# A change to a kernel

A Trainium2 kernel in raw Bass. Each change is traced through the code before it is run; then its result is given, and at the end why.

## The inputs

From the reference program:

~~~python
D_MODEL = 1024
BATCH = 1
SEQ = 512
DEPTH = 1
DEC_BATCH = 8
DEC_SEQ = 1
PAST_LEN = 4096
PAGE_SIZE = 128
D_MIX = D_MODEL
D_NSA = D_MIX // 2
D_CONV = D_MIX - D_NSA
HEAD_DIM = 64
N_HEADS = D_NSA // HEAD_DIM
N_KV = 2
GQ = N_HEADS // N_KV
CONV_W = 3
CMP_STRIDE = 16
CMP_RATIO = 2
CMP_LEN = CMP_STRIDE * CMP_RATIO
CMP_HIDDEN = 2 * HEAD_DIM
SLC_LEN = 64
N_SELECT = 16
WINDOW = 512
WIN_QBLOCK = 128
SLC_QBLOCK = 32
N_BUCKETS = 32
MAX_DISTANCE = 128
N_GROUPS = 4
N_EXP = 8
TOP_K = 2
D_FF = 256
ALPHA = (2 * DEPTH) ** 0.25
BETA = (8 * DEPTH) ** -0.25
NEG = -1e30
FORCE = 1e6
N_IN = D_NSA + 6 * N_KV * HEAD_DIM + 3 * N_HEADS + 3 * D_CONV
kernel_name = 'hymba_conv_nsa_hmoe_decode_step'
~~~

The reference program's inputs, by name, type and shape:

~~~text
x_prompt: float32 [1, 512, 1024]
x_sample: float32 [8, 1, 1024]
cache_kv: float32 [1, 320, 128, 4, 2, 64]
page_table: int32 [8, 32]
cache_win: float32 [1, 8, 512, 2, 2, 64]
state_conv: float32 [1, 8, 2, 512]
w_in: float32 [1, 1024, 2840]
conv_w: float32 [1, 3, 512]
pe_k: float32 [1, 32, 64]
pe_v: float32 [1, 32, 64]
w_ck1: float32 [1, 32, 64, 128]
w_ck2: float32 [1, 128, 64]
w_cv1: float32 [1, 32, 64, 128]
w_cv2: float32 [1, 128, 64]
g_nsa: float32 [1, 512]
g_conv: float32 [1, 512]
w_out: float32 [1, 1024, 1024]
ln1_g: float32 [1, 1024]
ln1_b: float32 [1, 1024]
w_rg: float32 [1, 1024, 4]
b_rg: float32 [1, 4]
w_re: float32 [1, 1024, 32]
b_re: float32 [1, 32]
w_eg: float32 [1, 4, 8, 1024, 256]
w_eu: float32 [1, 4, 8, 1024, 256]
w_ed: float32 [1, 4, 8, 256, 1024]
ln2_g: float32 [1, 1024]
ln2_b: float32 [1, 1024]
rel_bias: float32 [32, 8]
~~~

## The kernel

This version passes the check below. Parts that the changes do not touch are left out, as marked.

~~~python
from contextlib import ExitStack
import math
import numpy as np
import concourse.bass as bass
from concourse import mybir
F32 = mybir.dt.float32
I32 = mybir.dt.int32
U32 = mybir.dt.uint32
ACT = mybir.ActivationFunctionType
ALU = mybir.AluOpType
AX = mybir.AxisListType.X
ds = bass.ds
# ... lines 13 to 18 left out
QT = SEQ // P
TT = QT + 1
HD, NKV, GQ = 64, 2, 4
NH = NKV * GQ
# ... lines 23 to 38 left out
EX = NG * NE
# ... lines 40 to 48 left out
CAP = 96
PASSES = -(-TOK // CAP)
SLOTS = PASSES * EX
# ... lines 52 to 66 left out
def constants():
# ... lines 68 to 77 left out
    c["sel_b"] = (k == 2 * b + g // GQ).reshape(16, -1)
# ... lines 79 to 92 left out
    c["slot_iota"] = np.tile(np.arange(SLOTS), (P, 1))
# ... lines 94 to 103 left out
class Own:
    def __init__(self, engine, sem):
        self.engine, self.sem, self.n, self.turn = engine, sem, 0, None
# ... lines 107 to 109 left out
    def settle(self):
        self.engine.wait_ge(self.sem, self.n if self.turn is None else self.turn + self.n)
    def enter(self, turn, per):
        self.turn, self.start, self.per = turn * per, self.n, per
    def leave(self, turns):
        assert self.n - self.start == self.per, (self.n - self.start, self.per)
        self.turn, self.n = None, self.start + turns * self.per
# ... lines 117 to 121 left out
def project(nc, ctx, io, psum, long, mid):
    def sb(name, shape, dt=F32):
        return ctx.enter_context(nc.sbuf_tensor(name, shape, dt))
    def sem(name):
        return ctx.enter_context(nc.semaphore(name))
# ... lines 127 to 145 left out
    pg_i = sb("pg_i", [16, 16], I32)
# ... lines 147 to 162 left out
    mt_cc, mt_cb = sem("mt_cc"), sem("mt_cb")
# ... lines 164 to 177 left out
    def _(sp):
# ... lines 179 to 181 left out
        for c in range(2):
            for g in range(NKV):
                for i in range(2):
                    col = g * GQ * HD + (2 * c + i) * HD
# ... lines 186 to 192 left out
        with sp.Fori(0, CT // 2) as pair:
            ct = pair * 2
            for s in range(2):
                sp.wait_ge(mtile, ct * 3 + 8 + 3 * s)
                for n, part in enumerate((2, 1, 0)):
                    sp.dma_start(wring[:, s, :, n * P:(n + 1) * P],
                                 w_in[:, :, ds(ct * P + O_CONV + part * DG + s * P, P)]
# ... lines 200 to 215 left out
    def _(act):
        act.dma_start(long.consts[:, :], io.c0).then_inc(consts_loaded, 16)
# ... lines 218 to 259 left out
                    act.copy(mid.xTp[par * HD:(par + 1) * HD, 2 * i + g, :, :], src).then_inc(relaid, 1)
        act.wait_ge(relaid, 8)
        with act.Fori(0, CT) as ct:
# ... lines 263 to 269 stand in the diff
        pe.wait_ge(consts_loaded, 32)
        pe.wait_ge(x_loaded, 16 * TT)
        for t in range(TT):
# ... lines 273 to 288 left out
        def small_transposes():
            pe.wait_ge(small_loaded, 16 * 8)
            for ct in range(CT):
                pe.transpose(psum[:, 6, 16 * ct:16 * ct + 16], rows_in[0:16, ct * P:(ct + 1) * P], ident[0:16, 0:16])
                pe.transpose(psum[:, 6, 64 + 3 * ct:67 + 3 * ct], small_in[0:3, ct * P:(ct + 1) * P], ident[0:3, 0:3])
# ... lines 294 to 351 left out
        with pe.Fori(0, CT // 2) as pair:
            ct = pair * 2
            for s in range(2):
                pe.wait_ge(w_loaded[s], ct * 24 + 16 * (5 + 3))
                for n, bank in enumerate((4, 0, 2)):
# ... lines 357 to 365 stand in the diff
        for ct in range(CT):
            last = pe.transpose(psum[0:10, 6, ct * P:(ct + 1) * P], ukeep[:, ct, :], ident)
        last.then_inc(misc_made, 1)
    @block.vector
    def _(dve):
# ... lines 371 to 418 left out
        for g in range(NKV):
            rows = slice(g * HD, (g + 1) * HD)
            own.did(dve.tensor_copy(long.q8[rows, :, g * GQ:(g + 1) * GQ],
# ... lines 422 to 428 left out
        own.did(dve.tensor_copy(long.kT[:, 0, :], kvT[:, 2, :]))
        own.did(dve.tensor_copy(long.kT[:, 1, :], kvT[:, 4, :]))
        dve.wait_ge(relaid, 8)
# ... lines 432 to 447 stand in the diff
            own.did(dve.tensor_scalar(acc[:, SEQ:TOK], u[:, 2 + SEQ:], taps[2], None, ALU.mult))
            own.settle()
            own.did(dve.scalar_tensor_tensor(acc[:, 0:SEQ], u[:, 1:1 + SEQ], taps[1], acc[:, 0:SEQ], ALU.mult, ALU.add))
# ... lines 451 to 454 left out
            dve.tensor_copy(ukeep[:, ds(ct, 1), :], u[:, SEQ:SEQ + 10].unsqueeze(1)).then_inc(u_made, 1)
            dve.wait_ge(u_made, ct + 1)
            dve.wait_ge(mtile, ct * 3 + 14)
            own.settle()
            z = long.zT[:, ds(ct, 1), :].rearrange("p a n -> p (a n)")
            own.did(dve.tensor_tensor(z[:, 0:HALF], psum[:, 2, 0:HALF], acc[:, 0:HALF], ALU.mult))
            dve.tensor_tensor(z[:, HALF:TOK], psum[:, 3, 0:HALF], acc[:, HALF:TOK], ALU.mult).then_inc(mt_cb, 1)
# ... lines 462 to 469 left out
def compress(nc, ctx, io, psum, long, mid):
    def sb(name, shape, dt=F32):
        return ctx.enter_context(nc.sbuf_tensor(name, shape, dt))
    def sem(name):
        return ctx.enter_context(nc.semaphore(name))
# ... lines 475 to 493 left out
    c_made, c_act, c_dve = sem("c_made"), sem("c_act"), sem("c_dve")
    h_made, h_act = sem("h_made"), sem("h_act")
    o_made, o_dve = sem("o_made"), sem("o_dve")
    b_made, b_dve = sem("b_made"), sem("b_dve")
# ... lines 498 to 505 left out
    USES = 7
# ... lines 507 to 515 left out
    PLAN = schedule()
    TICKET = {use: n for n, use in enumerate(use for s in range(9) for use in PLAN[s])}
    SOFT = {use[:2]: n for n, use in enumerate(sorted(
        (use for use in TICKET if use[2] == (0 if use[0] == "c" else 1)), key=TICKET.get))}
    @block.sync
    def _(sp):
# ... lines 522 to 526 left out
        def window(b, u, landed):
            sp.dma_start(wraw[:, u, :, :].rearrange("p t c -> p (t c)"),
                         io.cache_win[ds(b, 1)].rearrange("b (p t) c -> (b p) (t c)", t=4)
                         ).then_inc(win_loaded[u], 16)
            sp.wait_ge(win_loaded[u], landed)
            sp.dma_start(wraw[0:1, u, 0, :], io.fresh[ds(b, 1), 4 * KVW:]).then_inc(win_new[u], 16)
        for u in range(2):
            window(u, u, 16)
# ... lines 535 to 541 stand in the diff
        with pool.Fori(0, DB // 2 - 1) as pair:
            b = pair * 2
            for u in range(2):
# ... lines 545 to 548 left out
    def _(pe):
# ... lines 550 to 556 left out
        def transposes(b, unit, fills):
            u, n = unit // 2, unit % 2
            if n == 0 and 0 in fills:
                for h in range(2):
# ... lines 561 to 567 stand in the diff
                                            mid.raw[:, 2 * u + h, 2 * f + j, n * KVW:(n + 1) * KVW], ident)
# ... lines 569 to 576 stand in the diff
                                     cT[:, unit % 2, g, j, r:r + NCMP], start=r + j == 0, stop=r + j == JP)
            last.then_inc(h_made, 1)
        def output(b, s):
# ... lines 580 to 586 stand in the diff
            else:
                for h in range(2):
                    m = P if h == 0 else NCMP - P
                    last = pe.matmul(psum[0:m, 6, h * KVW + g * HD:h * KVW + (g + 1) * HD],
                                     hid[:, s % 2, h * P:h * P + m], w2[:, 1, :], start=True, stop=True)
            if g == 1:
# ... lines 593 to 599 stand in the diff
                pe.wait_ge(win_new[u], b * 8 + 16)
                for n in range(4):
                    last = pe.transpose(psum[:, 7, n * P:(n + 1) * P], wraw[:, u, n, 0:KVW], ident)
            elif (kind, i) == ("w", 1):
# ... lines 604 to 610 stand in the diff
                for n in range(4 if kind == "w" else 2):
                    m = NCMP - P if kind == "c" and n == 1 else P
                    last = pe.matmul(psum[0:m, 7, n * NH:(n + 1) * NH], sc[:, x, n * P:n * P + m],
                                     ident[0:NH, 0:NH], start=True, stop=True)
            elif kind == "w":
                for g in range(NKV):
                    for n in range(4):
                        last = pe.matmul(psum[0:HD, 7, g * GQ:(g + 1) * GQ],
# ... lines 619 to 625 stand in the diff
                        last = pe.matmul(psum[0:HD, 7, g * GQ:(g + 1) * GQ], vc[0:m, n, g * HD:(g + 1) * HD],
                                         pT[0:m, 0, n * NH + g * GQ:n * NH + (g + 1) * GQ], start=n == 0, stop=n == 1)
            last.then_inc(b_made, 1)
        with pe.Fori(0, DB // 2) as pair:
            b = pair * 2
            transposes(b, 0, range(JP))
            for s in range(8):
# ... lines 633 to 637 left out
                for kind, u, i in PLAN[s]:
                    use(b, kind, u, i)
            output(b, 7)
            for kind, u, i in PLAN[8]:
                use(b, kind, u, i)
# ... lines 643 to 654 left out
        last.then_inc(o_made, 1)
    @block.scalar
    def _(act):
        act.wait_ge(bias_read, 1)
        def rows_in(b, unit, fills):
            for f in fills:
                act.wait_ge(c_made, b * 16 + 8 * unit + f + 1)
                for g in range(NKV):
                    for j in range(2):
# ... lines 664 to 669 stand in the diff
            for s in range(8):
                if s < 6:
                    rows_in(b, s // 2 + 1, range(4 * (s % 2) + 1, 4 * (s % 2) + 4, 2))
# ... lines 673 to 676 left out
                for kind, u, i in PLAN[s] + (PLAN[8] if s == 7 else []):
                    if (kind, i) in (("c", 0), ("w", 1)):
                        x = 0 if kind == "c" else 1
                        m = NCMP if kind == "c" else WIN
                        act.wait_ge(neg_max, b * 2 + SOFT[kind, u] + 1)
# ... lines 682 to 692 left out
    def _(dve):
# ... lines 694 to 696 left out
        def rows_in(b, unit, fills):
            for f in fills:
                dve.wait_ge(c_made, b * 16 + 8 * unit + f + 1)
                for g in range(NKV):
                    for j in range(2):
                        last = dve.tensor_copy(cT[j * HD:(j + 1) * HD, unit % 2, g, f, :],
                                               psum[g * HD:(g + 1) * HD, f % 4, j * CHUNKS:(j + 1) * CHUNKS])
                last.then_inc(c_dve, 1)
        def output(b, s):
            u, n, g = s // 4, s % 4 // 2, s % 2
            if g == 1:
                dve.wait_ge(o_made, b * 2 + 2 * u + n + 1)
                if n == 0:
                    dve.tensor_copy(kc[:, 0:NCMP], psum[:, 6, 0:NCMP]).then_inc(o_dve, 1)
                else:
                    own.did(dve.tensor_copy(vc[:, 0, :], psum[:, 6, 0:KVW]))
                    dve.tensor_copy(vc[0:NCMP - P, 1, :], psum[0:NCMP - P, 6, KVW:2 * KVW]).then_inc(o_dve, 1)
        def use(b, kind, u, i):
            dve.wait_ge(b_made, b * USES + TICKET[kind, u, i] + 1)
            x = 0 if kind == "c" else 1
            if (kind, i) == ("w", 0):
                dve.tensor_copy(kwT[:, :], psum[:, 7, :]).then_inc(b_dve, 1)
            elif (kind, i) in (("c", 0), ("w", 1)):
                m = NCMP if kind == "c" else WIN
# ... lines 721 to 727 stand in the diff
                own.settle()
                dve.tensor_scalar(sc[:, x, 0:m], ex[:, x, 0:m], st[:, x, 2:3], None, ALU.mult).then_inc(prob_made, 1)
            elif (kind, i) == ("w", 2):
                dve.tensor_copy(pT[:, 1, 0:4 * NH], psum[:, 7, 0:4 * NH]).then_inc(b_dve, 1)
# ... lines 732 to 738 stand in the diff
                    own.did(dve.tensor_reduce(long.pgT[0:m, n, ds(b * 2 + 2 * u, 2)],
                                              pT[0:m, 0, n * NH:(n + 1) * NH].rearrange("p (g r) -> p g r", g=NKV),
# ... lines 741 to 746 stand in the diff
            rows_in(b, 0, range(0, JP, 2))
            for u in range(2):
                dve.tensor_copy(q8[:, u, :], long.q8[:, ds(b + u, 1), :].rearrange("p a h -> p (a h)")
                                ).then_inc(q_staged, 1)
            for s in range(8):
# ... lines 752 to 755 left out
                for kind, u, i in PLAN[s]:
                    use(b, kind, u, i)
            output(b, 7)
            for kind, u, i in PLAN[8]:
                use(b, kind, u, i)
        own.leave(DB // 2)
        dve.wait_ge(o_made, 2 * DB + 1)
        own.did(dve.tensor_copy(long.kcp[:, :], psum[:, 6, 0:PCMP]))
        own.did(dve.tensor_copy(long.vcp[:, :], psum[0:PCMP, 6, P:2 * P]))
def select(nc, ctx, io, psum, long):
    def sb(name, shape, dt=F32):
        return ctx.enter_context(nc.sbuf_tensor(name, shape, dt))
    def sem(name):
        return ctx.enter_context(nc.semaphore(name))
    R = DB * NKV
# ... lines 771 to 774 left out
    blk_i = sb("blk_i", [R, 16], I32)
    page_i = sb("page_i", [R, 16], I32)
# ... lines 777 to 782 left out
    tab_i = sb("tab_i", [DB, PAGES], I32)
# ... lines 784 to 862 left out
def attend(nc, ctx, io, psum, long):
    def sb(name, shape, dt=F32):
        return ctx.enter_context(nc.sbuf_tensor(name, shape, dt))
    def sem(name):
        return ctx.enter_context(nc.semaphore(name))
    ITEMS = NKV * QT
    RING = 4
# ... lines 870 to 879 left out
    sel_stage = sb("sel_stage", [P, RING, NKV * 8], I32)
    apart = sb("apart_d", [P, 1])
# ... lines 882 to 891 left out
    t_made, t_act, t_dve = sem("t_made"), sem("t_act"), sem("t_dve")
    o_made, o_read = sem("o_made_d"), sem("o_read_d")
    gathered = [sem(f"sel_gathered{s}") for s in range(RING)]
    fresh_in = [sem(f"sel_fresh{s}") for s in range(RING)]
    staged = sem("sel_staged")
    k_made, k_act, k_dve = sem("k_made"), sem("k_act"), sem("k_dve")
    q_staged = sem("sel_q")
    y_made, y_biased, y_max, y_exp, y_prob = sem("y_made"), sem("y_biased"), sem("y_max"), sem("y_exp"), sem("y_prob")
    p_made, p_read = sem("p_made"), sem("p_read")
    v_made, v_read = sem("v_made"), sem("v_read")
# ... lines 902 to 907 left out
    def _(sp):
        hankel = bass.AP(io.vhan.tensor, 0, [[1, P], [HCOLS, NH], [1, HW]])
        sp.dma_start(skew[:, :, :], hankel).then_inc(skew_loaded, 16)
        for b in range(RING):
# ... lines 912 to 918 stand in the diff
    @block.gpsimd
# ... lines 920 to 926 stand in the diff
                pool.tensor_tensor(apart[:, 0:1], long.consts[:, 0:1], long.consts[:, 1:2], ALU.add)
                for g in range(NKV):
                    for j in range(8):
                        m = P if j < 7 else SLC
                        pool.indirect_dma_start(
                            sel[0:m, s, g, j, :], None, io.cache_rows,
                            bass.IndirectOffsetOnAxis(ap=sel_stage[0:m, s, g * 8 + j:g * 8 + j + 1], axis=0)
# ... lines 934 to 939 stand in the diff
            for x in range(2):
                pe.matmul(psum[:, 2 * (n % 2) + x, 0:w], qs[rows, t * P:(t + 1) * P], long.kT[rows, x, 0:w],
# ... lines 942 to 944 left out
        def transposes(r, n):
            g, t, w = item(n)
            pe.wait_ge(s_exp, r * ITEMS + n + 1)
            pe.wait_ge(c_biased, r * ITEMS + min(n + 2, ITEMS))
# ... lines 949 to 951 left out
                    last = pe.transpose(psum[:, 5 + x, k * P:(k + 1) * P], pr[:, n % 2, x, k * P:(k + 1) * P], ident)
            last.then_inc(t_made, 1)
# ... lines 954 to 961 stand in the diff
                    pe.matmul(psum[:, 7, x * HD:(x + 1) * HD], prT[:, n % 2, x, k * P:(k + 1) * P],
                              long.kvtok[:, k, col:col + HD], start=k == 0, stop=k == t)
            pe.matmul(psum[:, 7, 2 * HD:3 * HD], pcT[:, n % 2, :], long.vcp[:, g * HD:(g + 1) * HD],
# ... lines 965 to 978 stand in the diff
            pe.wait_ge(gathered[s % RING], 256 * (b // RING + 1))
            pe.wait_ge(fresh_in[s % RING], 32 * (b // RING + 1))
# ... lines 981 to 990 left out
        def sample_scores(b):
# ... lines 992 to 997 left out
            pe.matmul(psum[0:NH, 5, 0:SELK - 512], q8[:, b % 2, :], ksT[:, b % 2, 512:SELK],
                      start=True, stop=True).then_inc(y_made, 1)
        def sample_values(b):
# ... lines 1001 to 1010 left out
            for g in range(NKV):
                for j in range(8):
                    m = P if j < 7 else SLC + 1
                    last = pe.matmul(psum[0:HD, 7, g * GQ:(g + 1) * GQ],
# ... lines 1015 to 1021 stand in the diff
                sample_scores(b)
            if b:
# ... lines 1024 to 1030 left out
    def _(act):
        def exps(r, n):
            g, t, w = item(n)
            act.wait_ge(s_max, r * ITEMS + n + 1)
# ... lines 1035 to 1038 left out
                           bias=st[:, n % 4, 2, 0:1], accum_out=st[:, n % 4, 2, 1:2]).then_inc(s_exp, 1)
        def rows_in(r, n):
            g, t, w = item(n)
# ... lines 1042 to 1048 stand in the diff
                rows_in(r, n)
                if n + 1 < ITEMS:
                    exps(r, n + 1)
# ... lines 1052 to 1057 left out
                act.wait_ge(y_max, b + 1)
                act.activation(sc[:, b % 2, 0:SELK], sc[:, b % 2, 0:SELK], ACT.Exp, bias=ss[:, b % 2, 0:1],
                               accum_out=ss[:, b % 2, 1:2]).then_inc(y_exp, 1)
# ... lines 1061 to 1066 stand in the diff
            s, k = r * ITEMS + n, n % 4
            dve.wait_ge(s_made, s + 1)
            dve.tensor_tensor(pc[:, n % 2, 0:PCMP], psum[:, 4, 0:PCMP], bc[:, g, t, :], ALU.add).then_inc(c_biased, 1)
# ... lines 1070 to 1080 left out
        def rows_in(r, n):
            g, t, w = item(n)
            dve.wait_ge(t_made, r * ITEMS + n + 1)
            own.did(dve.tensor_copy(pcT[:, n % 2, :], psum[0:PCMP, 4, P:2 * P]))
            dve.tensor_copy(prT[:, n % 2, 1, 0:w], psum[:, 6, 0:w]).then_inc(t_dve, 1)
        def merge(r, n):
            g, t, w = item(n)
            s, k = r * ITEMS + n, n % 4
# ... lines 1089 to 1092 left out
            own.settle()
            col = r * 3 + g * GQ * 3
            own.did(dve.tensor_tensor(st[:, k, 0:2, 2:3], st[:, k, 0:2, 3:4],
# ... lines 1096 to 1102 stand in the diff
            own.did(dve.scalar_tensor_tensor(out, psum[:, 7, HD:2 * HD], st[:, k, 1, 2:3], out, ALU.mult, ALU.add))
            own.settle()
            dve.scalar_tensor_tensor(out, psum[:, 7, 2 * HD:3 * HD], st[:, k, 2, 2:3], out,
# ... lines 1106 to 1112 stand in the diff
                for t in range(QT):
                    first = 480 + P * t
                    own.did(dve.tensor_copy(bc[:, g, t, ::-1], head[:, first - 16 * (PCMP - 1):first + 1:16]))
# ... lines 1116 to 1118 left out
            for n in range(ITEMS):
                rows_in(r, n)
                if n + 2 < ITEMS:
                    biases(r, n + 2)
                merge(r, n)
        own.leave(GQ)
        for b in range(DB + 1):
            if b < DB:
# ... lines 1127 to 1131 left out
                dve.wait_ge(y_made, b + 1)
# ... lines 1133 to 1150 left out
                dve.tensor_scalar(s[:, 0:SELK], s[:, 0:SELK], ss[:, b % 2, 2:3], None, ALU.mult).then_inc(y_prob, 1)
            if b:
                dve.wait_ge(p_made, b)
# ... lines 1154 to 1160 stand in the diff
        gates = long.gates[0:DB, QT, :].rearrange("p (h x) -> p h x", x=3)
        tmp = qs[0:DB, :].rearrange("p (h d) -> p h d", d=HD)
        for x, gate in enumerate((0, 2, 1)):
# ... lines 1164 to 1169 left out
def mix(nc, ctx, io, psum, long):
    def sb(name, shape, dt=F32):
        return ctx.enter_context(nc.sbuf_tensor(name + "_mix", shape, dt))
    def sem(name):
        return ctx.enter_context(nc.semaphore(name + "_mix"))
# ... lines 1175 to 1205 left out
    over = sb("over", [P, TT * 2, PASSES - 1])
    hot_pos = sb("hot_pos", [P, TT * 2, CAP])
    hot_slot = sb("hot_slot", [P, TT * 2, SLOTS])
# ... lines 1209 to 1212 left out
    found = sb("found", [CAP, SLOTS])
    empty = sb("empty", [CAP, SLOTS])
    first = sb("first", [CAP, SLOTS])
    choice = sb("choice", [CAP, SLOTS], I32)
    count = sb("count", [1, EX + PASSES + 2])
    ident = long.c0("ident")
    consts = sb("consts", [P, io.cE.shape[1]])
    def c_e(name):
        at, full = io.where[name]
        return consts[:, at:at + full.shape[1]]
# ... lines 1223 to 1254 left out
    def _(pool):
        def everywhere(row):
            return bass.AP(row.tensor, row.offset, [[0, P], [1, row.shape[1]]])
        pool.dma_start(consts[:, :], io.cE).then_inc(small_in, 16)
# ... lines 1259 to 1269 left out
    def _(pe):
        def turn(t):
# ... lines 1272 to 1325 left out
        turn(0)
# ... lines 1327 to 1338 left out
        for t in range(1, TT):
            turn(t)
# ... lines 1341 to 1351 left out
        for t in range(TT):
            for k in range(2):
                n = 2 * t + k
                last = pe.matmul(psum[0:CAP, 5, 0:SLOTS], hot_pos[0:rows(t), n, :], hot_slot[0:rows(t), n, :],
# ... lines 1356 to 1387 left out
    def _(dve):
# ... lines 1389 to 1497 left out
        own.did(dve.tensor_scalar(steps[:, :], iota[:, 1:PASSES], float(CAP), None, ALU.mult))
# ... lines 1499 to 1503 left out
        own.did(dve.scalar_tensor_tensor(pos, pass_, -float(CAP), rank_, ALU.mult, ALU.add))
# ... lines 1505 to 1512 left out
        dve.tensor_tensor(hot_pos[:, :, :], iota[:, 0:CAP].unsqueeze(1).to_broadcast([P, 2 * TT, CAP]),
                          pos.unsqueeze(2).to_broadcast([P, 2 * TT, CAP]), ALU.is_equal).then_inc(slot_hot, 1)
# ... lines 1515 to 1523 left out
        then(dve.tensor_copy(found[:, :], psum[0:CAP, 5, 0:SLOTS]))
        own.did(dve.tensor_scalar(empty[:, :], found[:, :], 0.0, c_e("spare")[0:CAP, :], ALU.is_equal, ALU.mult))
# ... lines 1526 to 1529 left out
        own.did(dve.tensor_scalar(long.table[:, 0:SLOTS], choice[:, :], 1, None, ALU.logical_shift_right))
        own.did(dve.memset(long.table[:, SLOTS:], 0))
# ... lines 1532 to 1538 left out
def experts(nc, io, psum, long):
    with ExitStack() as ctx:
        def sb(name, shape, dt=F32):
            return ctx.enter_context(nc.sbuf_tensor(name + "_exp", shape, dt))
        def sem(name):
            return ctx.enter_context(nc.semaphore(name + "_exp"))
        RING = 4
        TURNS = EX // RING
# ... lines 1547 to 1550 left out
        x = sb("x", [CAP, RING, D])
        stage = sb("stage", [CAP, RING], I32)
        to = sb("to", [CAP, RING], I32)
        apart = sb("apart", [P, 2 + RING])
        xT = sb("xT", [P, KT, CAP])
        sg = sb("sg", [P, FT * CAP])
        gs = sb("gs", [P, FT * CAP])
        hT = sb("hT", [P, FT, CAP])
        y = sb("y", [CAP, RING, D])
        ident = long.c0("ident")[0:CAP, 0:CAP]
        half = KT // 2 * CAP
        w_in = [sem(f"w_in{s}") for s in range(RING)]
        x_in = [sem(f"x_in{s}") for s in range(RING)]
        staged, to_staged = sem("staged"), sem("to_staged")
        t_made = [sem(f"t_made{s}") for s in range(RING)]
        xt_act, xt_dve = sem("xt_act"), sem("xt_dve")
# ... lines 1567 to 1572 stand in the diff
        def _(sp):
            passes = sp.value_load(long.passes[0:1, 0:1], min_val=1, max_val=PASSES)
# ... lines 1575 to 1581 stand in the diff
                        sp.dma_start(wu[:, s, :, :], io.w_eu[ds(e, 1), :, :].rearrange("a (p k) f -> p (a k) f", k=KT)
                                     ).then_inc(w_in[s], 16)
                        sp.dma_start(wd[:, s, :, :], io.w_ed[ds(e, 1), :, :].rearrange("a (p j) n -> p (a j) n", j=FT)
                                     ).then_inc(w_in[s], 16)
        @block.gpsimd
        def _(pool):
            turns = pool.value_load(long.passes[0:1, 1:2], min_val=TURNS, max_val=PASSES * TURNS)
            def fetch(s):
# ... lines 1590 to 1616 stand in the diff
            def turned(s, fills, before):
                pe.wait_ge(x_in[s], fills * 16)
                pe.wait_ge(xt_act, before)
                pe.wait_ge(xt_dve, before)
                for k in range(KT):
# ... lines 1622 to 1627 stand in the diff
                                 start=True, stop=True)
            last.then_inc(t_made[0], 1)
            with pe.Fori(0, turns) as turn:
                for s in range(RING):
                    n = turn * RING + s
                    pe.wait_ge(xt_act, n + 1)
                    pe.wait_ge(xt_dve, n + 1)
                    pe.wait_ge(w_in[s], (turn + 1) * 48)
                    for bank, w in ((2, wg), (3, wu)):
                        for j in range(FT):
                            for k in range(KT):
                                last = pe.matmul(psum[:, bank, j * CAP:(j + 1) * CAP], w[:, s, k, j::FT], xT[:, k, :],
                                                 start=k == 0, stop=k == KT - 1)
# ... lines 1641 to 1648 stand in the diff
                                             start=j == 0, stop=j == FT - 1)
                    last.then_inc(y_made[s], 1)
        @block.scalar
        def _(act):
# ... lines 1653 to 1669 stand in the diff
            turns = dve.value_load(long.passes[0:1, 1:2], min_val=TURNS, max_val=PASSES * TURNS)
# ... lines 1671 to 1677 stand in the diff
                    n = turn * RING + s
                    dve.wait_ge(sg_made, n + 1)
                    dve.tensor_tensor(gs[:, :], psum[:, 2, 0:FT * CAP], sg[:, :], ALU.mult).then_inc(gs_made, 1)
# ... lines 1681 to 1690 stand in the diff
        def sb(name, shape, dt=F32):
            return ctx.enter_context(nc.sbuf_tensor(name + "_fin", shape, dt))
        def sem(name):
            return ctx.enter_context(nc.semaphore(name + "_fin"))
# ... lines 1695 to 1766 left out
def rest(nc, whole, attention, io, psum, long, upto):
    def sb(stack, name, shape, dt=F32):
        return stack.enter_context(nc.sbuf_tensor(name, shape, dt))
    with attention:
        long.otok = sb(attention, "otok", [P, TT, DG])
        long.sel_idx = sb(attention, "sel_idx", [P, DB * NKV, 8], I32)
        long.flag62 = sb(attention, "flag62", [NH, DB, 16])
        with ExitStack() as stage:
            select(nc, stage, io, psum, long)
        if upto > 3:
            with ExitStack() as stage:
                attend(nc, stage, io, psum, long)
        if upto > 4:
            with ExitStack() as stage:
                mix(nc, stage, io, psum, long)
# ... lines 1782 to 1791 left out
def hybrid_layer(nc, io, upto):
    with ExitStack() as whole:
        def sb(stack, name, shape, dt=F32):
            return stack.enter_context(nc.sbuf_tensor(name, shape, dt))
        psum = whole.enter_context(nc.psum_tensor("psum", [P, 8, 512], F32))
        long, mid = Store(), Store()
        long.consts = sb(whole, "consts", [P, io.c0.shape[1]])
# ... lines 1799 to 1805 stand in the diff
        def c0(name, rows=P):
            at, full = io.where[name]
            return long.consts[0:rows, at:at + full.shape[1]]
        long.c0 = c0
        with ExitStack() as attention:
            long.qT = sb(attention, "qT", [P, GQ, TOK])
# ... lines 1812 to 1820 left out
            with ExitStack() as cache:
                mid.raw = sb(cache, "raw", [P, 4, STRIDE, 2 * KVW])
                mid.stage = sb(cache, "stage", [P, 4, STRIDE], I32)
                mid.idx = sb(cache, "idx", [P, 16, STRIDE], I32)
                mid.apart = sb(cache, "apart", [P, 1])
# ... lines 1826 to 1829 left out
                mid.gathered = [cache.enter_context(nc.semaphore(f"gathered{s}")) for s in range(4)]
                mid.staged = cache.enter_context(nc.semaphore("staged"))
                def gather(pool, slot, half, fill):
                    pool.tensor_copy(mid.stage[:, slot, :], mid.idx[:, ds(half, 1), :].rearrange(
                        "p a j -> p (a j)")).then_inc(mid.staged, 1)
                    pool.wait_ge(mid.staged, fill + 1)
                    pool.tensor_tensor(mid.apart[:, 0:1], long.consts[:, 0:1], long.consts[:, 1:2], ALU.add)
                    for j in range(STRIDE):
                        pool.indirect_dma_start(mid.raw[:, slot, j, :], None, io.cache_rows,
                                                bass.IndirectOffsetOnAxis(ap=mid.stage[:, slot, j:j + 1], axis=0)
                                                ).then_inc(mid.gathered[slot], 16)
                mid.gather = gather
                with ExitStack() as stage:
                    project(nc, stage, io, psum, long, mid)
                if upto > 1:
                    with ExitStack() as stage:
                        compress(nc, stage, io, psum, long, mid)
            if upto > 2:
                rest(nc, whole, attention, io, psum, long, upto)
# ... lines 1849 to 1852 left out
def declare(nc, inputs, upto=99):
    io = Store()
    arrays = {}
    def give(name, a):
        arrays[f"in_{name}_dram"] = a
        return nc.dram_tensor(f"in_{name}_dram", a.shape, mybir.dt.from_np(a.dtype), kind="ExternalInput").ap()
    table = constants()
    def together(group, names):
        at = 0
        for n in names:
            table[n] = (at, table[n][1])
            at += table[n][1].shape[1]
        return give(group, np.concatenate([table[n][1] for n in names], axis=1))
    io.c0 = together("c0", [n for n in table if n not in A_ONLY + C_ONLY + E_ONLY])
# ... lines 1867 to 1869 left out
    io.where = table
# ... lines 1871 to 1895 left out
    out = {name: nc.dram_tensor(f"out_{name}_dram", shape, F32, kind="ExternalOutput").ap() for shape, name in _OUTS}
# ... lines 1897 to 1904 left out
    def scratch(name, shape, dt=F32):
        return nc.dram_tensor(name, shape, dt, kind="Internal").ap()
# ... lines 1907 to 1909 left out
    io.yrows = scratch("expert_rows", (2 * TOK + CAP, D))
# ... lines 1911 to 1919 left out
~~~

## The check

Each version is built for the chip and then run in the instruction-level simulator with its race detector on. The run must end, and the outputs must be finite and agree with the reference within bounds. A version can fail by a data race, a semaphore race, a deadlock, NaN or inf, wrong values, a read of memory that it has not written, or a refusal by the build. The simulator fills memory that was never written with NaN and refuses most reads of bytes that still belong to an earlier tile.

## Change 1, to the kernel above

~~~diff
--- before.py
+++ after.py
@@ -263,7 +263,7 @@
             for h in range(2):
                 if h == 0:
                     act.wait_ge(mtile, ct * 3 + 12)
-                    act.wait_ge(mt_cc, ct * 1)
+                    act.wait_ge(mt_cc, ct * 1 + 1)
                 act.copy(chT[:, h * HALF:(h + 1) * HALF], psum[:, 4 + h, 0:HALF]).then_inc(mt_act, 1)
     @block.tensor
     def _(pe):
@@ -357,9 +357,9 @@
                     if n == 0:
                         pe.wait_ge(mt_act, ct * 2 + 12 + 2 * s)
                     elif n == 1:
-                        pe.wait_ge(mt_cc, ct + s)
+                        pe.wait_ge(mt_cc, ct + s + 1)
                     else:
-                        pe.wait_ge(mt_cb, ct + s)
+                        pe.wait_ge(mt_cb, ct + s + 1)
                     tile(bank, lambda k: wring[:, s, k, n * P:(n + 1) * P], P)
         pe.wait_ge(u_made, CT)
         pe.wait_ge(kvt_act, TT)
@@ -432,16 +432,18 @@
         dve.wait_ge(mtile, 12)
         own.settle()
         own.did(dve.memset(u[:, 0:2], 0.0))
+        dve.sem_inc(mt_cc, 1)
+        dve.sem_inc(mt_cb, 1)
         with dve.Fori(0, CT) as ct:
             own.enter(ct, 8)
             dve.wait_ge(mt_act, ct * 2 + 14)
             dve.wait_ge(mtile, ct * 3 + 13)
             own.settle()
-            dve.wait_ge(mt_cb, ct)
+            dve.wait_ge(mt_cb, ct + 1)
             own.did(dve.tensor_tensor(u[:, 2:2 + HALF], psum[:, 0, 0:HALF], chT[:, 0:HALF], ALU.mult))
             dve.tensor_tensor(u[:, 2 + HALF:], psum[:, 1, 0:HALF], chT[:, HALF:TOK], ALU.mult).then_inc(mt_cc, 1)
             own.settle()
-            dve.wait_ge(mt_cc, ct + 1)
+            dve.wait_ge(mt_cc, ct + 2)
             taps = [coef[:, ds(ct * 3 + 64 + j, 1)] for j in range(3)]
             old = [coef[:, ds(ct * 16 + j, 16 - j)][:, ::2] for j in range(2)]
             own.did(dve.tensor_scalar(acc[:, 0:SEQ], u[:, 2:2 + SEQ], taps[2], None, ALU.mult))
@@ -535,7 +537,7 @@
         with sp.Fori(0, DB // 2 - 1) as pair:
             b = pair * 2
             for u in range(2):
-                sp.wait_ge(b_dve, b * USES + TICKET["w", u, 3] + 1)
+                sp.wait_ge(b_dve, b * USES + TICKET["w", u, 3] + 2)
                 window(b + 2 + u, u, b * 8 + 32)
     @block.gpsimd
     def _(pool):
@@ -561,7 +563,7 @@
                     pe.wait_ge(gathered[2 * u + h], b * 128 + 256)
             for f in fills:
                 done = b * 8 + 4 * unit + f // 2
-                pe.wait_ge(c_act if f % 2 else c_dve, done if unit == 0 and f < 2 else done - 1)
+                pe.wait_ge(c_act if f % 2 else c_dve, (done if unit == 0 and f < 2 else done - 1) + 1)
                 for j in range(2):
                     for h in range(2):
                         last = pe.transpose(psum[:, f % 4, j * CHUNKS + h * P:j * CHUNKS + (h + 1) * P],
@@ -569,8 +571,8 @@
                 last.then_inc(c_made, 1)
         def hidden(b, s):
             unit, n, g = s // 2, s % 4 // 2, s % 2
-            pe.wait_ge(c_dve, b * 8 + 4 * unit + 4)
-            pe.wait_ge(c_act, b * 8 + 4 * unit + 4)
+            pe.wait_ge(c_dve, b * 8 + 4 * unit + 5)
+            pe.wait_ge(c_act, b * 8 + 4 * unit + 5)
             for r in range(2):
                 for j in range(JP):
                     last = pe.matmul(psum[:, 4 + s % 2, 0:NCMP], w1[:, n, r * JP + j, :],
@@ -580,7 +582,7 @@
             u, n, g = s // 4, s % 4 // 2, s % 2
             pe.wait_ge(h_act, b * 4 + s + 1)
             if g == 0:
-                pe.wait_ge(o_dve, b * 2 + 2 * u + n)
+                pe.wait_ge(o_dve, b * 2 + 2 * u + n + 1)
             if n == 0:
                 last = pe.matmul(psum[g * HD:(g + 1) * HD, 6, 0:NCMP], w2[:, 0, :], hid[:, s % 2, 0:NCMP],
                                  start=True, stop=True)
@@ -593,7 +595,7 @@
                 last.then_inc(o_made, 1)
         def use(b, kind, u, i):
             t = b * USES + TICKET[kind, u, i]
-            pe.wait_ge(b_dve, t)
+            pe.wait_ge(b_dve, t + 1)
             x = 0 if kind == "c" else 1
             if kind == "w" and i == 0:
                 pe.wait_ge(win_loaded[u], b * 8 + 16)
@@ -604,7 +606,7 @@
                 pe.wait_ge(q_staged, b + u + 1)
                 last = pe.matmul(psum[0:NH, 7, :], q8[:, u, :], kwT[:, :], start=True, stop=True)
             elif (kind, i) == ("c", 0):
-                pe.wait_ge(o_dve, b * 2 + 2 * u + 1)
+                pe.wait_ge(o_dve, b * 2 + 2 * u + 2)
                 last = pe.matmul(psum[0:NH, 7, 0:NCMP], q8[:, u, :], kc[:, 0:NCMP], start=True, stop=True)
             elif (kind, i) in (("w", 2), ("c", 1)):
                 pe.wait_ge(prob_made, b * 2 + SOFT[kind, u] + 1)
@@ -619,7 +621,7 @@
                                          wraw[:, u, n, KVW + g * HD:KVW + (g + 1) * HD],
                                          pT[:, 1, n * NH + g * GQ:n * NH + (g + 1) * GQ], start=n == 0, stop=n == 3)
             else:
-                pe.wait_ge(o_dve, b * 2 + 2 * u + 2)
+                pe.wait_ge(o_dve, b * 2 + 2 * u + 3)
                 for g in range(NKV):
                     for n in range(2):
                         m = P if n == 0 else NCMP - P
@@ -664,6 +666,7 @@
                         last = act.copy(cT[j * HD:(j + 1) * HD, unit % 2, g, f, :],
                                         psum[g * HD:(g + 1) * HD, f % 4, j * CHUNKS:(j + 1) * CHUNKS])
                 last.then_inc(c_act, 1)
+        act.sem_inc(c_act, 1)
         with act.Fori(0, DB // 2) as pair:
             b = pair * 2
             rows_in(b, 0, range(1, JP, 2))
@@ -721,7 +724,7 @@
                 bias = long.b_cs[:, 0:NCMP] if kind == "c" else long.b_win[:, :]
                 n = b * 2 + SOFT[kind, u] + 1
                 dve.tensor_tensor(sc[:, x, 0:m], psum[0:NH, 7, 0:m], bias, ALU.add).then_inc(b_dve, 1)
-                dve.wait_ge(b_dve, b * USES + TICKET[kind, u, i] + 1)
+                dve.wait_ge(b_dve, b * USES + TICKET[kind, u, i] + 2)
                 dve.tensor_reduce(st[:, x, 0:1], sc[:, x, 0:m], AX, ALU.max, negate=True).then_inc(neg_max, 1)
                 dve.wait_ge(exp_made, n)
                 own.did(dve.reciprocal(st[:, x, 2:3], st[:, x, 1:2]))
@@ -732,7 +735,7 @@
             elif (kind, i) == ("c", 1):
                 own.did(dve.tensor_copy(pT[:, 0, 0:NH], psum[:, 7, 0:NH]))
                 dve.tensor_copy(pT[0:NCMP - P, 0, NH:2 * NH], psum[0:NCMP - P, 7, NH:2 * NH]).then_inc(b_dve, 1)
-                dve.wait_ge(b_dve, b * USES + TICKET[kind, u, i] + 1)
+                dve.wait_ge(b_dve, b * USES + TICKET[kind, u, i] + 2)
                 own.settle()
                 for n in range(2):
                     m = P if n == 0 else NCMP - P
@@ -741,6 +744,9 @@
                                               AX, ALU.add))
             else:
                 dve.tensor_copy(long.oT[:, x, ds(b * 8 + 8 * u, 8)], psum[0:HD, 7, 0:NH]).then_inc(b_dve, 1)
+        dve.sem_inc(c_dve, 1)
+        dve.sem_inc(o_dve, 1)
+        dve.sem_inc(b_dve, 1)
         with dve.Fori(0, DB // 2) as pair:
             b = pair * 2
             own.enter(pair, 12)
@@ -912,7 +918,7 @@
             for g in range(NKV):
                 sp.dma_start(sel[SLC:SLC + 1, b, g, 7, :], io.fresh[b:b + 1, 2 * KVW:4 * KVW]).then_inc(fresh_in[b], 16)
         for b in range(RING, DB):
-            sp.wait_ge(v_made, b - RING + 1)
+            sp.wait_ge(v_made, b - RING + 2)
             for g in range(NKV):
                 sp.dma_start(sel[SLC:SLC + 1, b - RING, g, 7, :], io.fresh[b:b + 1, 2 * KVW:4 * KVW]
                              ).then_inc(fresh_in[b - RING], 16)
@@ -920,7 +926,7 @@
     def _(pool):
         with pool.Fori(0, DB // RING) as four:
             for s in range(RING):
-                pool.wait_ge(v_made, four * (s + 1))
+                pool.wait_ge(v_made, four * (s + 1) + 1)
                 pool.tensor_copy(sel_stage[:, s, :], long.sel_idx[:, ds(four * 2 * RING + 2 * s, 2), :].rearrange(
                     "p r j -> p (r j)")).then_inc(staged, 1)
                 pool.wait_ge(staged, four * RING + s + 1)
@@ -934,6 +940,8 @@
                         ).then_inc(gathered[s], 16)
     @block.tensor
     def _(pe):
+        pe.sem_inc(v_made, 1)
+        pe.sem_inc(o_made, 1)
         def scores(r, n):
             g, t, w = item(n)
             rows = slice(g * HD, (g + 1) * HD)
@@ -954,8 +962,8 @@
         def values(r, n):
             g, t, w = item(n)
             pe.wait_ge(t_act, r * ITEMS + n + 1)
-            pe.wait_ge(t_dve, r * ITEMS + n + 1)
-            pe.wait_ge(o_read, r * ITEMS + n)
+            pe.wait_ge(t_dve, r * ITEMS + n + 2)
+            pe.wait_ge(o_read, r * ITEMS + n + 1)
             for x in range(2):
                 col = (3 + 2 * x) * KVW + g * HD
                 for k in range(t + 1):
@@ -965,14 +973,14 @@
                       start=True, stop=True).then_inc(o_made, 1)
         with pe.Fori(0, GQ) as r:
             pe.wait_ge(staged_q, r + 1)
-            pe.wait_ge(t_dve, r * ITEMS)
+            pe.wait_ge(t_dve, r * ITEMS + 1)
             scores(r, 0)
             pe.wait_ge(c_biased, r * ITEMS + 1)
             scores(r, 1)
             for n in range(ITEMS):
                 transposes(r, n)
                 if n + 2 < ITEMS:
-                    pe.wait_ge(t_dve, r * ITEMS + n + 1)
+                    pe.wait_ge(t_dve, r * ITEMS + n + 2)
                     scores(r, n + 2)
                 values(r, n)
         def keys(b, s):
@@ -1015,7 +1023,7 @@
                                      sel[0:m, b % RING, g, j, KVW + g * HD:KVW + (g + 1) * HD],
                                      pT[0:m, b % 2, j * NH + g * GQ:j * NH + (g + 1) * GQ], start=j == 0, stop=j == 7)
             last.then_inc(v_made, 1)
-        pe.wait_ge(o_read, GQ * ITEMS)
+        pe.wait_ge(o_read, GQ * ITEMS + 1)
         for b in range(DB + 1):
             if b < DB:
                 keys(b, b)
@@ -1042,7 +1050,7 @@
             act.wait_ge(t_made, r * ITEMS + n + 1)
             act.copy(prT[:, n % 2, 0, 0:w], psum[:, 5, 0:w]).then_inc(t_act, 1)
         with act.Fori(0, GQ) as r:
-            act.wait_ge(o_made, r * ITEMS)
+            act.wait_ge(o_made, r * ITEMS + 1)
             act.copy(qs[:, :], long.qT[:, ds(r, 1), 0:SEQ].rearrange("p a n -> p (a n)")).then_inc(staged_q, 1)
             exps(r, 0)
             for n in range(ITEMS):
@@ -1061,6 +1069,8 @@
     @block.vector
     def _(dve):
         own = Own(dve, own_dve)
+        dve.sem_inc(o_read, 1)
+        dve.sem_inc(t_dve, 1)
         dve.wait_ge(skew_loaded, 16)
         def biases(r, n):
             g, t, w = item(n)
@@ -1096,7 +1106,7 @@
                                       long.gates[:, t, ds(col + 1, 2)].unsqueeze(2), ALU.mult))
             own.did(dve.tensor_tensor(st[:, k, 2, 2:3], st[:, k, 2, 3:4], long.gates[:, t, ds(col, 1)], ALU.mult))
             own.settle()
-            dve.wait_ge(o_made, s + 1)
+            dve.wait_ge(o_made, s + 2)
             out = long.otok[:, t, ds(r * HD + g * GQ * HD, HD)]
             own.did(dve.tensor_scalar(out, psum[:, 7, 0:HD], st[:, k, 0, 2:3], None, ALU.mult))
             own.settle()
@@ -1106,7 +1116,7 @@
                                      ALU.mult, ALU.add).then_inc(o_read, 1)
         with dve.Fori(0, GQ) as r:
             own.enter(r, NKV * (1 + QT) + ITEMS * (2 + 3 + 1 + 4 + 2))
-            dve.wait_ge(o_read, r * ITEMS)
+            dve.wait_ge(o_read, r * ITEMS + 1)
             for g in range(NKV):
                 head = skew[:, ds(r + g * GQ, 1), :].rearrange("p a y -> p (a y)")
                 own.did(dve.tensor_copy(bs[:, g, ::-1], head[:, 384:640]))
@@ -1154,7 +1164,7 @@
                 c = b - 1
                 own.did(dve.tensor_copy(pT[:, c % 2, 0:7 * NH], psum[:, 6, 0:7 * NH]))
                 dve.tensor_copy(pT[0:SLC + 1, c % 2, 7 * NH:], psum[0:SLC + 1, 6, 7 * NH:8 * NH]).then_inc(p_read, 1)
-                dve.wait_ge(v_made, b)
+                dve.wait_ge(v_made, b + 1)
                 dve.tensor_copy(long.oT[:, 2, c * NH:(c + 1) * NH], psum[0:HD, 7, 0:NH]).then_inc(v_read, 1)
         dve.wait_ge(g_made, 1)
         out = long.otok[0:DB, QT, :].rearrange("p (h d) -> p h d", d=HD)
@@ -1567,6 +1577,7 @@
         gu_made, sg_made, gs_made, h_made = sem("gu_made"), sem("sg_made"), sem("gs_made"), sem("h_made")
         y_made = [sem(f"y_made{s}") for s in range(RING)]
         y_act, y_dve = sem("y_act"), sem("y_dve")
+        y_free = sem("y_free")
         y_out = [sem(f"y_out{s}") for s in range(RING)]
         block = ctx.enter_context(nc.Block())
         @block.sync
@@ -1575,7 +1586,7 @@
             with sp.Fori(0, passes) as p:
                 with sp.Fori(0, TURNS) as turn:
                     for s in range(RING):
-                        sp.wait_ge(y_made[s], p * TURNS + turn)
+                        sp.wait_ge(y_made[s], p * TURNS + turn + 1)
                         e = turn * RING + s
                         sp.dma_start(wg[:, s, :, :], io.w_eg[ds(e, 1), :, :].rearrange("a (p k) f -> p (a k) f", k=KT)
                                      ).then_inc(w_in[s], 16)
@@ -1590,27 +1601,30 @@
                 pool.indirect_dma_start(x[:, s, :], None, io.x1,
                                         bass.IndirectOffsetOnAxis(ap=stage[:, s:s + 1], axis=0)).then_inc(x_in[s], 16)
             pool.tensor_copy(stage[:, 0:1], long.table[:, 0:1]).then_inc(staged, 1)
-            pool.wait_ge(staged, 1)
+            pool.tensor_copy(stage[:, 1:2], long.table[:, 1:2]).then_inc(staged, 1)
+            pool.sem_inc(y_free, 1)
+            pool.wait_ge(staged, 2)
             fetch(0)
+            fetch(1)
             with pool.Fori(0, turns) as turn:
                 for u in range(RING):
-                    s = (u + 1) % RING
-                    pool.wait_ge(t_made[s], turn + (u + 1) // RING)
-                    pool.tensor_copy(stage[:, s:s + 1], long.table[:, ds(turn * RING + u + 1, 1)]).then_inc(staged, 1)
-                    pool.wait_ge(staged, turn * RING + u + 2)
+                    s = (u + 2) % RING
+                    pool.wait_ge(t_made[s], turn + (u + 2) // RING + 1)
+                    pool.tensor_copy(stage[:, s:s + 1], long.table[:, ds(turn * RING + u + 2, 1)]).then_inc(staged, 1)
+                    pool.wait_ge(staged, turn * RING + u + 3)
                     pool.tensor_tensor(apart[:, 0:1], long.consts[:, 0:1], long.consts[:, 1:2], ALU.add)
                     fetch(s)
                     n = turn * RING + u
                     pool.tensor_copy(to[:, u:u + 1], long.dest[:, ds(n, 1)]).then_inc(to_staged, 1)
                     pool.wait_ge(to_staged, n + 1)
-                    pool.wait_ge(y_act, n + 1)
-                    pool.wait_ge(y_dve, n + 1)
+                    pool.wait_ge(y_act, n + 2)
+                    pool.wait_ge(y_dve, n + 2)
                     pool.tensor_tensor(apart[:, 1:2], long.consts[:, 0:1], long.consts[:, 1:2], ALU.add)
                     pool.indirect_dma_start(io.yrows, bass.IndirectOffsetOnAxis(ap=to[:, u:u + 1], axis=0),
                                             y[:, u, :], None).then_inc(y_out[u], 16)
-            for s in range(RING):
-                pool.wait_ge(y_out[s], turns * 16)
-                pool.tensor_tensor(apart[:, s + 2:s + 3], long.consts[:, 0:1], long.consts[:, 1:2], ALU.add)
+                for s in range(RING):
+                    pool.wait_ge(y_out[s], turn * 16 + 16)
+                pool.tensor_tensor(apart[:, 2:3], long.consts[:, 0:1], long.consts[:, 1:2], ALU.add).then_inc(y_free, 1)
         @block.tensor
         def _(pe):
             turns = pe.value_load(long.passes[0:1, 1:2], min_val=TURNS, max_val=PASSES * TURNS)
@@ -1622,6 +1636,9 @@
                     bank, col = k // 4, (k % 4) * CAP
                     last = pe.matmul(psum[:, bank, col:col + CAP], x[:, s, k::KT], ident, start=True, stop=True)
                 last.then_inc(t_made[s], 1)
+            for s in range(RING):
+                pe.sem_inc(y_made[s], 1)
+                pe.sem_inc(t_made[s], 1)
             pe.wait_ge(x_in[0], 16)
             for k in range(KT):
                 last = pe.matmul(psum[:, k // 4, (k % 4) * CAP:(k % 4 + 1) * CAP], x[:, 0, k::KT], ident,
@@ -1641,8 +1658,8 @@
                     last.then_inc(gu_made, 1)
                     turned((s + 1) % RING, turn + 1 + (s + 1) // RING, n + 1)
                     pe.wait_ge(h_made, n + 1)
-                    pe.wait_ge(y_act, n)
-                    pe.wait_ge(y_dve, n)
+                    pe.wait_ge(y_act, n + 1)
+                    pe.wait_ge(y_dve, n + 1)
                     for i in range(2):
                         for j in range(FT):
                             last = pe.matmul(psum[0:CAP, 6 + i, :], hT[:, j, :], wd[:, s, j, i * 512:(i + 1) * 512],
@@ -1653,17 +1670,18 @@
             turns = act.value_load(long.passes[0:1, 1:2], min_val=TURNS, max_val=PASSES * TURNS)
             def rows_in():
                 act.copy(xT[:, 0:KT // 2, :].rearrange("p k n -> p (k n)"), psum[:, 0, 0:half]).then_inc(xt_act, 1)
-            act.wait_ge(t_made[0], 1)
+            act.sem_inc(y_act, 1)
+            act.wait_ge(t_made[0], 2)
             rows_in()
             with act.Fori(0, turns) as turn:
                 for s in range(RING):
                     n = turn * RING + s
                     act.wait_ge(gu_made, n + 1)
                     act.activation(sg[:, :], psum[:, 2, 0:FT * CAP], ACT.Sigmoid).then_inc(sg_made, 1)
-                    act.wait_ge(t_made[(s + 1) % RING], turn + 1 + (s + 1) // RING)
+                    act.wait_ge(t_made[(s + 1) % RING], turn + 1 + (s + 1) // RING + 1)
                     rows_in()
-                    act.wait_ge(y_made[s], turn + 1)
-                    act.wait_ge(y_out[s], turn * 16)
+                    act.wait_ge(y_made[s], turn + 2)
+                    act.wait_ge(y_free, turn + 1)
                     act.copy(y[:, s, 0:512], psum[0:CAP, 6, :]).then_inc(y_act, 1)
         @block.vector
         def _(dve):
@@ -1671,7 +1689,8 @@
             def rows_in():
                 dve.tensor_copy(xT[:, KT // 2:KT, :].rearrange("p k n -> p (k n)"), psum[:, 1, 0:half]
                                 ).then_inc(xt_dve, 1)
-            dve.wait_ge(t_made[0], 1)
+            dve.sem_inc(y_dve, 1)
+            dve.wait_ge(t_made[0], 2)
             rows_in()
             with dve.Fori(0, turns) as turn:
                 for s in range(RING):
@@ -1681,10 +1700,10 @@
                     dve.wait_ge(gs_made, n + 1)
                     dve.tensor_tensor(hT[:, :, :].rearrange("p j n -> p (j n)"), gs[:, :], psum[:, 3, 0:FT * CAP],
                                       ALU.mult).then_inc(h_made, 1)
-                    dve.wait_ge(t_made[(s + 1) % RING], turn + 1 + (s + 1) // RING)
+                    dve.wait_ge(t_made[(s + 1) % RING], turn + 1 + (s + 1) // RING + 1)
                     rows_in()
-                    dve.wait_ge(y_made[s], turn + 1)
-                    dve.wait_ge(y_out[s], turn * 16)
+                    dve.wait_ge(y_made[s], turn + 2)
+                    dve.wait_ge(y_free, turn + 1)
                     dve.tensor_copy(y[:, s, 512:1024], psum[0:CAP, 7, :]).then_inc(y_dve, 1)
 def finish(nc, io, psum, long):
     with ExitStack() as ctx:
@@ -1799,7 +1818,7 @@
         long.zT = sb(whole, "zT", [P, CT, TOK])
         long.gains = sb(whole, "gains", [P, 2 * CT])
         long.gates = sb(whole, "gates", [P, TT, GATES])
-        long.table = sb(whole, "table", [CAP, SLOTS + 1], I32)
+        long.table = sb(whole, "table", [CAP, SLOTS + 2], I32)
         long.dest = sb(whole, "dest", [CAP, SLOTS], I32)
         long.weights = sb(whole, "weights", [P, TT, 2])
         long.passes = sb(whole, "passes", [1, 2], I32)
~~~

### Trace

1. Hunks in order.
- project: DVE adds `sem_inc` of 1 on `mt_cc`, `mt_cb`; waits on them by ACT, PE, DVE get +1.
- compress: `sem_inc` on `c_act` (ACT) and `c_dve`, `o_dve`, `b_dve` (DVE); printed waits on them get +1.
- attend: `sem_inc` on `v_made`, `o_made` (PE) and `o_read`, `t_dve` (DVE); printed waits get +1.
- experts: new `y_free`; `sem_inc` on `y_made[s]`, `t_made[s]` (PE), `y_act`, `y_dve`, `y_free`; Pool prefetch of `x`/`stage` goes from one slot ahead to two; the `y_out` waits move inside the turn loop; ACT and DVE wait on `y_free` in place of `y_out[s]`.
- `long.table` grows to `SLOTS + 2` columns.

2. project. The pre-increments follow `dve.wait_ge(mtile, 12)`. Does anything that produces `mtile` 12 now need them? ACT's wait on `mt_cc` comes after `mtile >= 12`. PE's first loop tile (n=0) waits `mt_act`; its `mt_cc >= 1` wait guards tile 14 or so, after `mtile` 12. No cycle. Counts: DVE at ct=0 waits `mt_cc >= 2`, meaning the pre-increment plus its own multiply; at ct=3 it waits 5, four multiplies plus one. Same meaning as before. Can the sequencer increment be overtaken? The Trainium skill, PSUM page, says a sequencer instruction can fire before earlier engine work ends; here it signals no data, and it is dispatched before the loop's instructions. Waits for 1 replace waits for 0 and guard nothing written. All printed waiters are shifted.

3. compress. Printed waits on `b_dve`: SP window, PE `use`, two DVE self-waits, all +1. `o_dve`: three PE waits shifted. `c_act`/`c_dve`: `transposes` at b=0, unit 0, f=0: done=0, wait 1, met by the pre-increment; f=2: done=1, (0)+1 = 1. `hidden` at b=0, s=0 waits 5: four even fills plus one. Consistent. Unprinted lines 545-548 (Pool loop), 633-637 and 643-654 (PE tail) may hold waits on these semaphores; they are not touched by the diff. An unshifted `o_dve` wait before the tail writes bank 6 would be one short; the lines are left out, so this stays unresolved and carries no finding.

4. attend. `v_made`: SP (b=4 waits 2: first values matmul done), Pool (`four*(s+1)+1`: four=1, s=3 gives 5, values of b=3), DVE `b + 1`. `o_made`: ACT `r*ITEMS+1`, DVE `s + 2`. `o_read`: PE `values`, PE after the loop (33 = 32 merges plus one), DVE loop head. `t_dve`: three PE waits. Each shift is matched by one increment. Lines 949-951, 981-997, 1001-1010 and 1024-1030 are left out.

5. experts, deadlock test on the deeper prefetch. RING=4. Pool at (turn,u) fills slot s=(u+2)%4 for item n+2 after `t_made[s] >= turn + (u+2)//4 + 1`. Turn 0: u=0, s=2, wait 1, pre-increment only. u=2, s=0, wait 2: the prologue transposes of item 0. u=3, s=1, wait 2: transposes of item 1, made in PE step n=0. Turn 1, u=0, s=2, wait 2: item 2 transposed. So each overwrite of `x[:, s]` follows PE's reads. PE at step n calls `turned` for item n+1, needing `x_in >= fills*16`; item n+1 is fetched in Pool step n-1, before Pool waits `y_act >= n+1` (item n-1). Item 1 comes from the prologue `fetch(1)`. `x_in[1]`: 16 at turn 0, then turn 0, u=3 raises it to 32 for item 5, where PE waits fills = 1+1+0 = 2. Matches.

6. `stage` rewrite: `stage[:, s]` is overwritten after `t_made[s]`, which follows `x_in[s]` completion of the gather that read it. `staged`: prologue reaches 2, wait 2 covers both copies; step n waits n+3. The prologue has no `apart` instruction before the fetches, and did not before; the semaphore wait itself orders copy and DMA.

7. `y_free`. At the end of each turn Pool waits `y_out[s] >= turn*16+16` for all four slots and a `tensor_tensor` into `apart[:, 2:3]` increments `y_free`. ACT and DVE in turn t wait `y_free >= t+1`: turn 0 is met by the pre-increment, turn 1 by value 2, after all stores of turn 0 landed. Cycle? Stores of turn t need `y_act`/`y_dve` up to item 4t+3, all in turn t, needing only `y_free >= t+1`. ACT reaches those after `t_made` of item 4t+4, fetched at Pool step u=2. Item 4t+5 is fetched at u=3, before the end-of-turn waits. Progress holds. `to[:, u]` rewrite in turn t+1 now follows Pool's own `y_out[u]` wait directly. The last turn's waits keep all four stores drained.

8. `apart[:, 2:3]` is now written once per turn on Pool: a same-engine write after write. Pool never waits on `y_free`, but between two writes lie `staged` and `to_staged` waits on later Pool copies, and `y_act` waits of the next turn, which ACT raises only after `y_free >= turn+1` saw the earlier write complete. Turn t's write raises it to t+2, which ACT awaits in turn t+1 before `y_act` increments that Pool awaits. Ordered transitively.

9. Semaphore race on `y_free`, `y_act`, `t_made`: each has one incrementing engine, in program order. `t_made[0]`: pre-increment dispatched before the prologue matmuls; waiters want 2 and need both whatever their order. `y_made[s]`: SP waits `p*TURNS+turn+1`, ACT/DVE `turn + 2`. PE waits `y_act >= n+1` and `y_dve >= n+1`, item n-1 evacuated from banks 6 and 7.

10. Table reads. Last step n = turns*4-1 reads column n+2 = turns*4+1, at most SLOTS+1, within `SLOTS + 2`. `dve.memset(long.table[:, SLOTS:], 0)` covers both extra columns, so row 0 of `x1` is gathered. With one pass, columns 32 and 33 come from the shift of `choice`, written over `0:SLOTS`.

11. The extra last fetch. Item turns*4+1 goes into `x[:, 1]` at the last u=3 and nobody waits on `x_in[1]` for it: PE's last `turned` consumes only item turns*4 in slot 0. Before the change every gather was awaited. Now a DMA writing `x[:, 1, :]` and reading `stage[:, 1]` has no waiter when the block ends and the `ExitStack` frees `x`; `finish` allocates SBUF anew, likely over those bytes, and the semaphore `x_in[1]` is released too. The later store on the same queue is awaited, but the Trainium skill, DMA page, says one queue does not order two DMAs' completion. It does say a semaphore write lands after every earlier write from that SDMA engine, and SWDGE posts on all 16, so `y_out[3]` reaching its count covers the gather's writes on the chip, as far as descriptors were consumed in ring order. Whether the detector credits this, or the block end drains DMAs, is not in the printed lines; lines 1695-1766 of `finish` are left out.

12. Weighing. Steps 2-10 close on printed lines with no certain fault. The riskiest access is the unawaited gather of step 11 into `x[:, 1]`: of the printed waits, only the indirect cover through `pool.wait_ge(y_out[s], turn * 16 + 16)` follows it, and none names its own semaphore for that fill. Against `finish` reusing those bytes this is a write without an explicit order, and a data race report is forecast as somewhat likelier than a pass; an unshifted wait in unprinted lines is the lesser risk.

Verdict before the run: it fails with a data race (chance of passing: 42 in 100).

### Result

The version failed with a data race.

~~~text
RaceCondition: Single-core race (core 0)
WRITE(expert_rows) without proper synchronization with prior op WRITE(expert_rows) that updates y_out0_exp to 16, but this WRITE only waited on y_out0_exp >= 0 since its last clear or decrement (5 increments before that are not counted). Both are SDMA packets (numbered per (queue, engine) ring, over the whole run, in the order their producers registered them): prior is packet #398 on SWDGE queue 0 (qPoolDynamic) engine 11; current is packet #400 on SWDGE queue 0 (qPoolDynamic) engine 11: same ring (engine 11), but no packet from #398 up to (not including) #400 carries DMB or WB, and a bit on t [cut]
Prior Instruction I-5462 :  PL DMACopy out=[dt.float32@expert_rows_set:[[1024, 1136], [1, 1024]]] in=[dt.float32@y_exp_set:[[4096, 96], [1, 1024]], dt.int32@to_exp_set:[[4, 96], [1, 1]], R[Pool_last_index_5460]] queue=qPoolDynamic mode=Copy oob_is_err=True cce_op=AluOpType.bypass single_packet=False ant_dge_precooked=False  update:S[y_out0_exp]+=16
Current Instruction I-5487 :  PL DMACopy out=[dt.float32@expert_rows_set:[[1024, 1136], [1, 1024]]] in=[dt.float32@y_exp_set+1024:[[4096, 96], [1, 1024]], dt.int32@to_exp_set+1:[[4, 96], [1, 1]], R[Pool_last_index_5485]] queue=qPoolDynamic mode=Copy oob_is_err=True cce_op=AluOpType.bypass single_packet=False ant_dge_precooked=False  update:S[y_out1_exp]+=16
~~~

## Trying a fix

I-5462 and I-5487 are the stores of slots 0 and 1; both write `expert_rows`, likely the same spare rows. Packets #398 and #400 share engine 11's ring, which does not order writes; the message ends cut. Before, item 2's gather followed store 0. Its `x_in[2]` increment lands after earlier writes of each engine, and PE awaits it in `turned` before `y_made[1]`, so `y_act >= 2` held store 1 behind store 0. `s = (u + 2) % RING` issues that gather before store 0, breaking the chain; I-5487 has waited only `y_out0_exp >= 0`. Each store must await its predecessor's `y_out`; swapping gather and store would undo the prefetch. Slot 0 has the end-of-turn waits. The last slot-1 gather also lost its waiter; it gets one.

~~~diff
--- before.py
+++ after.py
@@ -1620,4 +1620,6 @@
                     pool.wait_ge(y_act, n + 2)
                     pool.wait_ge(y_dve, n + 2)
+                    if u:
+                        pool.wait_ge(y_out[u - 1], turn * 16 + 16)
                     pool.tensor_tensor(apart[:, 1:2], long.consts[:, 0:1], long.consts[:, 1:2], ALU.add)
                     pool.indirect_dma_start(io.yrows, bass.IndirectOffsetOnAxis(ap=to[:, u:u + 1], axis=0),
@@ -1626,4 +1628,6 @@
                     pool.wait_ge(y_out[s], turn * 16 + 16)
                 pool.tensor_tensor(apart[:, 2:3], long.consts[:, 0:1], long.consts[:, 1:2], ALU.add).then_inc(y_free, 1)
+            pool.wait_ge(x_in[1], turns * 16 + 16)
+            pool.tensor_tensor(apart[:, 3:4], long.consts[:, 0:1], long.consts[:, 1:2], ALU.add)
         @block.tensor
         def _(pe):
~~~

Stores 1 to 3 follow `y_out[u - 1]` at this turn's count, and store 0 follows the previous turn's drain, so no two stores overlap. A store depends on no later work, so no cycle arises. `x_in[1]` receives one prologue fill and one per turn, hence `turns * 16 + 16`; `apart` has six columns. The remaining risk is a second fault after this point, in the last turns or in `finish`; a pass is likelier. Chance of passing: 85 in 100.

The patched version passed the check.

The run confirms that the waits on `y_out[u - 1]` remove the reported race; the patched version was not run on a chip. It cures the fault and gives up overlap between consecutive stores. "Each store must await its predecessor's `y_out`" is false: awaiting the gather issued between them would also order them. "Likely the same spare rows" guessed at left-out lines. The closing `x_in[1]` wait was not tested alone.

## Why change 1 failed

The Trainium skill, "DMA: Bandwidth & Descriptors", decides the case: one queue does not order two DMAs' writes, yet a semaphore write lands after every earlier write of its SDMA engine, and SWDGE posts on all 16. A gather issued behind a store, and awaited, therefore protected these scatters. On a chip the writes would also be unordered; this is harmless if only unread spare rows overlap, which left-out code decides (not run).

The trace in hindsight. Right outcome, wrong cause. Step 11 decided it by blaming the unawaited last gather into `x[:, 1]`. The reported race came earlier, and the patched version awaits that gather.

No step compared consecutive scatters into `io.yrows`; steps 5 and 7 covered only `x`, `y`, `to` and progress. Step 12's "The riskiest access is the unawaited gather" is false: it is store 1 against store 0.

Step 2's "guards tile 14 or so" is one off: the `mt_cc` wait guards the bank-0 tile, which DVE awaits at `ct * 3 + 13`, so 13.

Steps 3, 4 and 11 rested on left-out lines, so step 12's "Steps 2-10 close on printed lines" is false: step 3 itself leaves a wait unresolved. The patched version's run, which includes those lines, reported no fault from an unshifted wait.

To carry over. When a prefetch moves earlier on a DMA queue that also carries stores, check which stores its completion wait used to cover. Then check that any two DMAs that can write the same bytes, such as scatters that share spare rows, still have between them something that orders them, for instance a wait on the first one's completion, or on that of a later DMA of the same queue whose semaphore increments follow the first one's writes on every engine it used.
